# Placement and count of the PE warm-up matmuls around the RMS statistics, with a semaphore wait added in front of them

A Trainium2 kernel in raw Bass, reviewed for correctness before it was run.

## The reference

~~~python
import jax
import jax.numpy as jnp
from jax import lax
import numpy as np
D_MODEL = 1024
BATCH = 1
SEQ = 512
DEPTH = 2
CHUNK = 64
D_FF = 2816
D_CONV = 512
CONV_WIDTH = 31
GLA_HEADS = 4
GLA_DK = 64
GLA_DV = 128
D_GLA = GLA_HEADS * GLA_DV
D_MIX = D_CONV + D_GLA
GATE_RANK = 16
GATE_TAU = 16.0
N_MOD = 9
EPS = 1e-6
SPLITS = (D_CONV, 2 * D_CONV, 2 * D_CONV + GLA_HEADS * GLA_DK, 2 * D_CONV + 2 * GLA_HEADS * GLA_DK, 2 * D_CONV + 2 * GLA_HEADS * GLA_DK + D_GLA, 2 * D_CONV + 2 * GLA_HEADS * GLA_DK + 2 * D_GLA)
D_IN = SPLITS[-1] + GATE_RANK
kernel_name = 'hybrid_conformer_gla_macaron'
def rmsnorm(x, g):
    xf = x.astype(jnp.float32)
    y = xf * lax.rsqrt(jnp.mean(xf * xf, axis=-1, keepdims=True) + EPS)
    return (y * g.astype(jnp.float32)).astype(x.dtype)
def layernorm(x, g, b):
    xf = x.astype(jnp.float32)
    xc = xf - jnp.mean(xf, axis=-1, keepdims=True)
    y = xc * lax.rsqrt(jnp.mean(xc * xc, axis=-1, keepdims=True) + EPS)
    return (y * g.astype(jnp.float32) + b.astype(jnp.float32)).astype(x.dtype)
def modulate(h, shift, scale):
    return h * (1 + scale) + shift
def swiglu(h, w_in, w_out):
    gate, up = jnp.split(h @ w_in, 2, axis=-1)
    return (jax.nn.silu(gate) * up) @ w_out
def conformer_conv(a, b, w_dw, b_dw, g_ln, b_ln):
    u = a * jax.nn.sigmoid(b)
    u = jnp.pad(u, ((0, 0), (CONV_WIDTH - 1, 0), (0, 0)))
    y = lax.conv_general_dilated(u, w_dw.astype(u.dtype)[:, None, :], window_strides=(1,), padding='VALID', dimension_numbers=('NWC', 'WIO', 'NWC'), feature_group_count=D_CONV)
    return jax.nn.silu(layernorm(y + b_dw, g_ln, b_ln))
def gla(q, k, v, r, glr, w_gate_up, b_gate, g_norm):
    bsz, seq, _ = q.shape
    n = seq // CHUNK
    f32 = jnp.float32
    def heads(t, d):
        return t.astype(f32).reshape(bsz, n, CHUNK, GLA_HEADS, d).transpose(0, 3, 1, 2, 4)
    log_a = jax.nn.log_sigmoid((glr @ w_gate_up + b_gate).astype(f32)) / GATE_TAU
    qh = heads(q, GLA_DK) * (GLA_DK ** -0.5)
    kh = heads(k, GLA_DK)
    vh = heads(v, GLA_DV)
    bc = jnp.cumsum(heads(log_a, GLA_DK), axis=3)
    b_end = bc[:, :, :, -1:, :]
    q_fwd = qh * jnp.exp(bc)
    att_fwd = jnp.einsum('bhnik,bhnjk->bhnij', q_fwd, kh * jnp.exp(-bc))
    att_bwd = jnp.einsum('bhnik,bhnjk->bhnij', qh * jnp.exp(-bc), kh * jnp.exp(bc))
    tri = jnp.tril(jnp.ones((CHUNK, CHUNK), dtype=bool))
    o = jnp.einsum('bhnij,bhnjv->bhniv', jnp.where(tri, att_fwd, att_bwd), vh)
    u = jnp.einsum('bhnjk,bhnjv->bhnkv', kh * jnp.exp(b_end - bc), vh)
    g = jnp.exp(b_end[:, :, :, 0, :])
    def step(state, inp):
        g_c, u_c = inp
        return g_c[..., None] * state + u_c, state
    s0 = jnp.zeros((bsz, GLA_HEADS, GLA_DK, GLA_DV), f32)
    _, s_prev = lax.scan(step, s0, (jnp.moveaxis(g, 2, 0), jnp.moveaxis(u, 2, 0)))
    o = o + jnp.einsum('bhnik,nbhkv->bhniv', q_fwd, s_prev)
    o = o * lax.rsqrt(jnp.mean(o * o, axis=-1, keepdims=True) + EPS) * g_norm.astype(f32)[:, None, None, :]
    o = o.transpose(0, 2, 3, 1, 4).reshape(bsz, seq, D_GLA)
    return (o * jax.nn.silu(r.astype(f32))).astype(q.dtype)
def setup_inputs(seed: int = 0) -> dict:
    key = jax.random.key(seed)
    ks = jax.random.split(key, 26)
    L = DEPTH
    def nrm(k, shape, scale):
        return jax.random.normal(k, shape, jnp.float32) * scale
    return {
        'x': nrm(ks[0], (BATCH, SEQ, D_MODEL), 1.0),
        'c': nrm(ks[1], (BATCH, D_MODEL), 1.0),
        'w_ada': nrm(ks[2], (L, D_MODEL, N_MOD * D_MODEL), 0.5 * D_MODEL ** -0.5),
        'b_ada': nrm(ks[3], (L, N_MOD * D_MODEL), 0.02),
        'g_norm_ffn1': 1.0 + nrm(ks[4], (L, D_MODEL), 0.02),
        'w_ffn1_in': nrm(ks[5], (L, D_MODEL, 2 * D_FF), D_MODEL ** -0.5),
        'w_ffn1_out': nrm(ks[6], (L, D_FF, D_MODEL), D_FF ** -0.5),
        'g_norm_mix': 1.0 + nrm(ks[7], (L, D_MODEL), 0.02),
        'w_in': nrm(ks[8], (L, D_MODEL, D_IN), D_MODEL ** -0.5),
        'w_dw': nrm(ks[9], (L, CONV_WIDTH, D_CONV), CONV_WIDTH ** -0.5),
        'b_dw': nrm(ks[10], (L, D_CONV), 0.02),
        'g_conv_ln': 1.0 + nrm(ks[11], (L, D_CONV), 0.02),
        'b_conv_ln': nrm(ks[12], (L, D_CONV), 0.02),
        'w_gate_up': nrm(ks[13], (L, GATE_RANK, GLA_HEADS * GLA_DK), GATE_RANK ** -0.5),
        'b_gate': nrm(ks[14], (L, GLA_HEADS * GLA_DK), 0.02),
        'g_gla_norm': 1.0 + nrm(ks[15], (L, GLA_HEADS, GLA_DV), 0.02),
        'w_out': nrm(ks[16], (L, D_MIX, D_MODEL), D_MIX ** -0.5),
        'g_norm_ffn2': 1.0 + nrm(ks[17], (L, D_MODEL), 0.02),
        'w_ffn2_in': nrm(ks[18], (L, D_MODEL, 2 * D_FF), D_MODEL ** -0.5),
        'w_ffn2_out': nrm(ks[19], (L, D_FF, D_MODEL), D_FF ** -0.5),
        'g_norm_final': 1.0 + nrm(ks[20], (D_MODEL,), 0.02),
        'w_ada_final': nrm(ks[21], (D_MODEL, 2 * D_MODEL), 0.5 * D_MODEL ** -0.5),
        'b_ada_final': nrm(ks[22], (2 * D_MODEL,), 0.02),
    }
def reference(x, c, w_ada, b_ada, g_norm_ffn1, w_ffn1_in, w_ffn1_out, g_norm_mix, w_in, w_dw, b_dw, g_conv_ln, b_conv_ln, w_gate_up, b_gate, g_gla_norm, w_out, g_norm_ffn2, w_ffn2_in, w_ffn2_out, g_norm_final, w_ada_final, b_ada_final):
    bsz = x.shape[0]
    c_act = jax.nn.silu(c)
    for l in range(DEPTH):
        mod = (c_act @ w_ada[l] + b_ada[l]).reshape(bsz, N_MOD, 1, D_MODEL)
        h = modulate(rmsnorm(x, g_norm_ffn1[l]), mod[:, 0], mod[:, 1])
        x = x + 0.5 * mod[:, 2] * swiglu(h, w_ffn1_in[l], w_ffn1_out[l])
        h = modulate(rmsnorm(x, g_norm_mix[l]), mod[:, 3], mod[:, 4])
        a, b, q, k, v, r, glr = jnp.split(h @ w_in[l], SPLITS, axis=-1)
        y_conv = conformer_conv(a, b, w_dw[l], b_dw[l], g_conv_ln[l], b_conv_ln[l])
        y_gla = gla(q, k, v, r, glr, w_gate_up[l], b_gate[l], g_gla_norm[l])
        x = x + mod[:, 5] * (jnp.concatenate([y_conv, y_gla], axis=-1) @ w_out[l])
        h = modulate(rmsnorm(x, g_norm_ffn2[l]), mod[:, 6], mod[:, 7])
        x = x + 0.5 * mod[:, 8] * swiglu(h, w_ffn2_in[l], w_ffn2_out[l])
    fmod = (c_act @ w_ada_final + b_ada_final).reshape(bsz, 2, 1, D_MODEL)
    return modulate(rmsnorm(x, g_norm_final), fmod[:, 0], fmod[:, 1])
_drawn_inputs = setup_inputs
def setup_inputs(seed=0):
    import zlib
    import numpy as np
    out = dict(_drawn_inputs(seed))
    spreads = {}
    factors = {'g_norm_ffn1': 8.0,
     'g_norm_mix': 6.582,
     'b_dw': 53.677,
     'g_conv_ln': 64.0,
     'b_conv_ln': 64.0,
     'b_gate': 8.0,
     'g_gla_norm': 8.0,
     'g_norm_ffn2': 8.0,
     'g_norm_final': 9.134,
     'b_ada_final': 2.767}
    for name, (base, spread) in spreads.items():
        noise = np.random.default_rng([zlib.crc32(name.encode()), seed]).standard_normal(out[name].shape)
        drawn = base * np.exp(spread * noise) if base else spread * noise
        out[name] = jnp.asarray(drawn.astype(out[name].dtype))
    for name, factor in factors.items():
        out[name] = (out[name] * factor).astype(out[name].dtype)
    return out
~~~

## The kernel before

This version passed the check below.

Parts that the change does not touch are left out, as marked.

~~~python
from contextlib import ExitStack
import concourse.bass as bass
from concourse import mybir
F32 = mybir.dt.float32
F32R = mybir.dt.float32r
U32 = mybir.dt.uint32
ALU = mybir.AluOpType
ACT = mybir.ActivationFunctionType
P = 128
LAYERS = 2
D = 1024
T = 512
DK = D // P
D_FF = 2816
FK = D_FF // P
N_MOD = 9
EPS = 1e-6
HEADS = 4
CHUNK = 64
NCHUNK = T // CHUNK
TB = T // P
TAPS = 31
HEAD_TAPS = 10
CK = 4
RANK = 16
TAU = 16.0
D_IN = 2576
KU, CU = 4, 256
AHEAD = 4
BLOCKS = D_FF // CU
PAIRS = D // CU
OUT_UNITS = -(-FK // KU)
IN_UNITS = 4 * BLOCKS
FFN_UNITS = IN_UNITS + PAIRS * OUT_UNITS
ZIN_UNITS = 20
MIX_UNITS = ZIN_UNITS + 2 * PAIRS
LAYER_UNITS = 2 * FFN_UNITS + MIX_UNITS
FFN_BASE = (0, FFN_UNITS + MIX_UNITS)
MIX_BASE = FFN_UNITS
ZIN_COLS = (0, 512, 256, 768, 1024, 1280, 1536, 1792, 2048, 2304)
GLR_COL = 2560
assert IN_UNITS % AHEAD == 0 and (PAIRS * OUT_UNITS) % AHEAD == 0 and MIX_UNITS % AHEAD == 0
assert BLOCKS % 2 == 1 and OUT_UNITS * 2 % AHEAD == 0
MIX_OUT = ((0, 0), (1, 0), (0, 1), (1, 1), (2, 0), (2, 1), (3, 0), (3, 1))
ADA_PRE = 2
ADA_SLOTS = 2
ADA_IN = (BLOCKS - 1) // 2
ADA_OUT = PAIRS // 2
assert ADA_IN + 2 * ADA_OUT == N_MOD
def trunk(nc, xT, cT, w_ada, b_adaT, g_normT, w_ffn1_in, w_ffn1_out, w_in, w_glr, w_ffn2_in, w_ffn2_out, w_out,
          w_dwT, mix_colsT, w_gate_up, outT):
    ffn_in = [w.rearrange("l (c k p) n -> p (l c) k n", p=P, k=KU) for w in (w_ffn1_in, w_ffn2_in)]
    ffn_out = [w.rearrange("l (k p) n -> p (l k) n", p=P) for w in (w_ffn1_out, w_ffn2_out)]
    z_in = w_in.rearrange("l (c k p) n -> p (l c) k n", p=P, k=KU)
    y_out = w_out.rearrange("l (c k p) n -> p (l c) k n", p=P, k=KU)
    ada = w_ada.rearrange("(k p) n -> p k n", p=P)
    with ExitStack() as ctx:
        def sem(name):
            return ctx.enter_context(nc.semaphore(name))
        top = [-(-nc.sbuf_base // 64) * 64]
        def place(name, shape, dt=F32, at=None):
            size = 1
            for n in shape[1:]:
                size *= n
            size *= 4
            off = top[0] if at is None else at[0]
            (top if at is None else at)[0] = off + -(-size // 32) * 32
            return nc.alloc_sbuf_tensor_at(name, shape, dt, offset=off)
        x = place("x", [P, DK, T])
        h_hi = place("h_hi", [P, DK, T], F32R)
        h_lo = place("h_lo", [P, DK, T], F32R)
        raw = place("raw", [P, AHEAD, KU, CU])
        w_hi = place("w_hi", [P, AHEAD, KU, CU], F32R)
        w_lo = place("w_lo", [P, AHEAD, KU, CU], F32R)
        ada_raw = place("ada_raw", [P, ADA_SLOTS, D])
        ada_acc = place("ada_acc", [P, D])
        tmp = place("tmp", [P, 3, T])
        ssq = place("ssq", [P, T])
        inv = place("inv", [P, TB])
        ones = place("ones", [P, P])
        eps = place("eps", [P, 1])
        ident = place("ident", [P, P])
        mask_f = place("mask_f", [P, P])
        mask_b = place("mask_b", [P, P])
        mod = place("mod", [P, N_MOD, DK])
        b_ada = place("b_ada", [P, LAYERS * N_MOD + 2, DK])
        g_norm = place("g_norm", [P, 3 * LAYERS + 1, DK])
        gain = place("gain", [P, DK])
        gate = place("gate", [P, DK])
        c_act = place("c_act", [P, DK])
        shared = top[0]
        ffn_map = [shared]
        g_hi = place("g_hi", [P, FK, T], F32R, ffn_map)
        g_lo = place("g_lo", [P, FK, T], F32R, ffn_map)
        pre_map = [shared]
        pre = place("pre", [P, ADA_PRE, DK, D], F32, pre_map)
        mix_map = [shared]
        PAD = TAPS - 1
        glu = place("glu", [P, CK, PAD + T], F32, mix_map)
        conv = place("conv", [P, CK, T], F32, mix_map)
        bc = place("bc", [P, 2, T], F32, mix_map)
        k_bwd = place("k_bwd", [P, 2, T], F32, mix_map)
        k_fwd = place("k_fwd", [P, 2, T], F32, mix_map)
        k_end = place("k_end", [P, 2, T], F32, mix_map)
        q_fwd = place("q_fwd", [P, 2, T], F32, mix_map)
        q_bwd = place("q_bwd", [P, 2, T], F32, mix_map)
        v = place("v", [P, TB, HEADS * P], F32, mix_map)
        att = place("att", [P, HEADS, T], F32, mix_map)
        k_endT = place("k_endT", [P, 2, T], F32, mix_map)
        prod = place("prod", [P, 3, T], F32, [mix_map[0]])
        state = place("state", [P, 2, NCHUNK - 1, P], F32, mix_map)
        r_act = place("r_act", [P, HEADS, T], F32, mix_map)
        inv_o = place("inv_o", [P, HEADS, TB], F32, mix_map)
        end_exp = place("end_exp", [P, 2, NCHUNK], F32, mix_map)
        w_dw = place("w_dw", [P, CK, TAPS], F32, mix_map)
        cols = place("cols", [P, 18], F32, mix_map)
        glr_raw = place("glr_raw", [P, DK, RANK], F32, mix_map)
        glr_hi = place("glr_hi", [P, DK, RANK], F32R, mix_map)
        glr_lo = place("glr_lo", [P, DK, RANK], F32R, mix_map)
        glr = place("glr", [RANK, T], F32, mix_map)
        up_w = place("up_w", [RANK, 2 * P], F32, mix_map)
        restart = place("restart", [P, T], F32, mix_map)
        assert max(ffn_map[0], pre_map[0], mix_map[0]) <= nc.sbuf_usable_end, (ffn_map, pre_map, mix_map)
        b_dw, g_ln, b_ln, b_gate, g_gla = (cols[:, a:b] for a, b in ((0, 4), (4, 8), (8, 12), (12, 14), (14, 18)))
        bank = [ctx.enter_context(nc.psum_tensor(f"bank{i}", [P, T], F32)) for i in range(8)]
        IN_GATE, IN_UP, OUT_A, OUT_B = (0, 1), (2, 3), (4, 5), (6, 7)
        ADA_BANK_IN, ADA_BANK_OUT, STAT, SPREAD, SPARE = 6, 2, 1, 7, 0
        WARM = 4
        w_loaded = [sem(f"w_loaded{s}") for s in range(AHEAD)]
        w_round = sem("w_round")
        w_split = sem("w_split")
        w_used = sem("w_used")
        even_done = sem("even_done")
        par_loaded = sem("par_loaded")
        pre_loaded = [sem(f"pre_loaded{b}") for b in range(ADA_PRE * DK)]
        x_loaded = sem("x_loaded")
        mixp_loaded = sem("mixp_loaded")
        ada_loaded = [sem(f"ada_loaded{s}") for s in range(ADA_SLOTS)]
        ada_mac = sem("ada_mac")
        ada_sum = sem("ada_sum")
        mod_ready = sem("mod_ready")
        pre_mac = sem("pre_mac")
        c_ready = sem("c_ready")
        const_ready = sem("const_ready")
        x_ready = sem("x_ready")
        sq_ready = sem("sq_ready")
        ssq_ready = sem("ssq_ready")
        stat_ready = sem("stat_ready")
        rms_root = sem("rms_root")
        rms_step = sem("rms_step")
        spread = sem("spread")
        gain_ready = sem("gain_ready")
        xn_ready = sem("xn_ready")
        h_round = sem("h_round")
        h_ready = sem("h_ready")
        silu_done = sem("silu_done")
        g_ready = sem("g_ready")
        g_round = sem("g_round")
        g_split = sem("g_split")
        gate_ready = sem("gate_ready")
        final_ready = sem("final_ready")
        stored = sem("stored")
        built = sem("built")
        sig_done = sem("sig_done")
        glu_done = sem("glu_done")
        tap_done = {i: sem(f"tap_done{i}") for i in (0, 2, 3)}
        tap_total = {0: TAPS, 2: TAPS, 3: HEAD_TAPS}
        pair_sum = sem("pair_sum")
        sq_sum = sem("sq_sum")
        prod_ready = sem("prod_ready")
        PROD = (TAPS, TAPS - HEAD_TAPS)
        pool_tap = sem("pool_tap")
        glrw_round = sem("glrw_round")
        glrw_split = sem("glrw_split")
        glr_done = sem("glr_done")
        glr_out = sem("glr_out")
        z_done = sem("z_done")
        soft = sem("soft")
        logsig = sem("logsig")
        scanned = sem("scanned")
        diff = sem("diff")
        exps = sem("exps")
        qk_done = sem("qk_done")
        v_out = sem("v_out")
        r_out = sem("r_out")
        att_mm = sem("att_mm")
        att_sel = sem("att_sel")
        kT_mm = sem("kT_mm")
        kT_out = sem("kT_out")
        u_mm = sem("u_mm")
        st = sem("st")
        o_mm = sem("o_mm")
        o_sq = sem("o_sq")
        o_gated = sem("o_gated")
        oss_mm = sem("oss_mm")
        o_root = sem("o_root")
        o_inv = sem("o_inv")
        o_spread = sem("o_spread")
        o_norm = sem("o_norm")
        y_round = sem("y_round")
        y_ready = sem("y_ready")
        mean_mm = sem("mean_mm")
        centred = sem("centred")
        c_sq = sem("c_sq")
        var_mm = sem("var_mm")
        ln_root = sem("ln_root")
        ln_inv = sem("ln_inv")
        ln_spread = sem("ln_spread")
        ln_done = sem("ln_done")
        c_act_done = sem("c_act_done")
        POOL_TAPS = sum(PROD) - 1
        BUILDS = 4
        CONSTS = 11
        def o_square(h):
            return (q_bwd if h < 2 else k_fwd)[:, h % 2, :]
        def o_tile(h):
            return (k_bwd if h < 2 else k_end)[:, h % 2, :]
        block = ctx.enter_context(nc.Block())
        @block.sync
        def _(sp):
            sp.dma_start(c_act[:], cT).then_inc(par_loaded, 16)
            sp.dma_start(b_ada[:], b_adaT).then_inc(par_loaded, 16)
            sp.dma_start(g_norm[:], g_normT).then_inc(par_loaded, 16)
            sp.dma_start(x[:], xT.rearrange("(k p) t -> p k t", p=P)).then_inc(x_loaded, 16)
            for b in range(ADA_PRE):
                for k in range(DK):
                    sp.dma_start(pre[:, b, k, :], ada[:, k, b * D:(b + 1) * D]).then_inc(pre_loaded[b * DK + k], 16)
            def load(unit, slot, src, tiles=KU):
                sp.wait_ge(w_split, unit + 1)
                sp.dma_start(raw[:, slot, 0:tiles, :], src).then_inc(w_loaded[slot], 16)
            def load_block(l, f, base, b, s):
                for half in range(2):
                    for c in range(2):
                        load(base + 4 * b + 2 * half + c, (s + 2 * half + c) % AHEAD,
                             ffn_in[f][:, 2 * l + c, :, bass.ds(b * CU + half * D_FF, CU)])
            def load_ffn(l, f):
                base = l * LAYER_UNITS + FFN_BASE[f]
                load_block(l, f, base, 0, 0)
                with sp.Fori(0, (BLOCKS - 1) // 2) as j:
                    for i in range(2):
                        load_block(l, f, base, 2 * j + 1 + i, 0)
                with sp.Fori(0, PAIRS // 2) as j:
                    for i in range(2):
                        for n in range(OUT_UNITS):
                            tiles = min(KU, FK - n * KU)
                            q = i * OUT_UNITS + n
                            load(base + IN_UNITS + j * 2 * OUT_UNITS + q, q % AHEAD,
                                 ffn_out[f][:, bass.ds(l * FK + n * KU, tiles), bass.ds((2 * j + i) * CU, CU)], tiles)
            with sp.Fori(0, LAYERS) as l:
                load_ffn(l, 0)
                base = l * LAYER_UNITS + MIX_BASE
                for n, col in enumerate(ZIN_COLS):
                    for c in range(2):
                        load(base + 2 * n + c, (2 * n + c) % AHEAD, z_in[:, 2 * l + c, :, col:col + CU])
                for n, (p_, c) in enumerate(MIX_OUT):
                    load(base + ZIN_UNITS + n, n % AHEAD, y_out[:, 2 * l + c, :, p_ * CU:(p_ + 1) * CU])
                load_ffn(l, 1)
            load_block(0, 0, LAYERS * LAYER_UNITS, 0, 0)
            for k in range(DK):
                sp.wait_ge(final_ready, k + 1)
                sp.dma_start(outT[k * P:(k + 1) * P, :], x[:, k, :]).then_inc(stored, 16)
            sp.wait_ge(stored, 16 * DK)
        @block.gpsimd
        def _(pool):
            def load_ada(blk):
                for k in range(DK):
                    pool.wait_ge(ada_mac, (blk - ADA_PRE) * DK + k + 1)
                    pool.dma_start(ada_raw[:, k % ADA_SLOTS, :],
                                   ada[:, k, bass.ds(blk * D, D)]).then_inc(ada_loaded[k % ADA_SLOTS], 16)
            pool.memset(eps[:], EPS).then_inc(const_ready, 1)
            pool.memset(ones[:], 1.0).then_inc(const_ready, 1)
            pool.memset(mask_f[:], 1.0).then_inc(const_ready, 1)
            pool.memset(mask_b[:], 1.0).then_inc(const_ready, 1)
            pool.memset(ident[:], 0.0).then_inc(const_ready, 1)
            pool.wait_ge(const_ready, 5)
            pool.affine_select(out=ident[:], in_=ident[:], compare_op=ALU.not_equal, fill=1.0, base=0,
                               pattern=[[-1, P]], channel_multiplier=1).then_inc(const_ready, 1)
            pool.affine_select(out=mask_f[:], in_=mask_f[:], compare_op=ALU.is_ge, fill=0.0, base=0,
                               pattern=[[1, P]], channel_multiplier=-1).then_inc(const_ready, 1)
            pool.affine_select(out=mask_b[:], in_=mask_b[:], compare_op=ALU.is_ge, fill=0.0, base=-1,
                               pattern=[[-1, P]], channel_multiplier=1).then_inc(const_ready, 1)
            pool.wait_ge(const_ready, 8)
            pool.memset(mask_f[0:CHUNK, CHUNK:P], 0.0).then_inc(const_ready, 1)
            pool.memset(mask_b[CHUNK:P, 0:CHUNK], 0.0).then_inc(const_ready, 1)
            pool.memset(mask_b[0:CHUNK, CHUNK:P], 0.0).then_inc(const_ready, 1)
            with pool.Fori(0, LAYERS) as l:
                with pool.Fori(0, ADA_IN) as j:
                    load_ada(l * N_MOD + j + ADA_PRE)
                with pool.Fori(0, ADA_OUT) as j:
                    load_ada(l * N_MOD + j + (ADA_PRE + ADA_IN))
                pool.wait_ge(w_used, l * LAYER_UNITS + MIX_BASE)
                pool.dma_start(w_dw[:], w_dwT[:, bass.ds(l, 1), :, :].rearrange("p l c t -> p (l c) t")).then_inc(mixp_loaded, 16)
                pool.dma_start(cols[:], mix_colsT[:, bass.ds(l, 1), :].rearrange("p l c -> p (l c)")).then_inc(mixp_loaded, 16)
                pool.dma_start(glr_raw[:], w_glr[:, bass.ds(l * DK, DK), :]).then_inc(mixp_loaded, 16)
                pool.dma_start(up_w[:], w_gate_up[:, bass.ds(l, 1), :].rearrange("r l c -> r (l c)")).then_inc(mixp_loaded, 16)
                pool.memset(glu[:, :, 0:PAD], 0.0).then_inc(built, 1)
                pool.memset(att[:], 0.0).then_inc(built, 1)
                by_chunk = restart[:].rearrange("p (c j) -> p c j", j=CHUNK)
                pool.memset(by_chunk[:, :, 0:1], 0.0).then_inc(built, 1)
                pool.memset(by_chunk[:, :, 1:CHUNK], 1.0).then_inc(built, 1)
                for a in range(POOL_TAPS):
                    pool.wait_ge(prod_ready, l * sum(PROD) + a + 2)
                    if a == TAPS - 1:
                        pool.wait_ge(tap_done[3], l * HEAD_TAPS + HEAD_TAPS)
                    if a:
                        pool.wait_ge(pool_tap, l * POOL_TAPS + a)
                    i = 1 if a < TAPS - 1 else 3
                    pool.tensor_tensor(conv[:, i, :], conv[:, i, :], prod[:, a % 3, :], ALU.add).then_inc(pool_tap, 1)
                with pool.Fori(0, ADA_OUT) as j:
                    load_ada(l * N_MOD + j + (ADA_PRE + ADA_IN + ADA_OUT))
        @block.tensor
        def _(pe):
            def three(out, a_hi, a_lo, b_hi, b_lo, first, last):
                nc.tensor.matmul(out, a_hi, b_hi, start=first, stop=False)
                nc.tensor.matmul(out, a_hi, b_lo, start=False, stop=False)
                return nc.tensor.matmul(out, a_lo, b_hi, start=False, stop=last)
            def unit(u, slot, banks, rhs_hi, rhs_lo, k0, total):
                pe.wait_ge(w_split, u + 1 + AHEAD)
                for k in range(KU):
                    for m in range(2):
                        mm = three(bank[banks[m]][:], w_hi[:, slot, k, m * P:(m + 1) * P], w_lo[:, slot, k, m * P:(m + 1) * P],
                                   rhs_hi[:, k0 + k, :], rhs_lo[:, k0 + k, :], k0 + k == 0, k0 + k == total - 1)
                mm.then_inc(w_used, 1)
            def unit_as_ready(u, slot, banks, rhs_hi, rhs_lo, k0, total, rounded, split, at, tiles=KU,
                              ends_pair=False):
                pe.wait_ge(w_split, u + 1 + AHEAD)
                for k in range(tiles):
                    first, last = k0 + k == 0, k0 + k == total - 1
                    w = [(w_hi[:, slot, k, m * P:(m + 1) * P], w_lo[:, slot, k, m * P:(m + 1) * P]) for m in range(2)]
                    pe.wait_ge(rounded, at + k + 1)
                    for m in range(2):
                        nc.tensor.matmul(bank[banks[m]][:], w[m][0], rhs_hi[:, k0 + k, :], start=first, stop=False)
                        nc.tensor.matmul(bank[banks[m]][:], w[m][1], rhs_hi[:, k0 + k, :], start=False, stop=False)
                    pe.wait_ge(split, at + k + 1)
                    for m in range(2):
                        mm = nc.tensor.matmul(bank[banks[m]][:], w[m][0], rhs_lo[:, k0 + k, :], start=False, stop=last)
                        if ends_pair and k == tiles - 1 and m == 0:
                            mm.then_inc(even_done, 1)
                mm.then_inc(w_used, 1)
            def unit_by_tile(u, slot, banks, rhs_hi, rhs_lo, k0, tiles=KU):
                pe.wait_ge(w_split, u + 1 + AHEAD)
                for m in range(2):
                    for k in range(tiles):
                        mm = three(bank[banks[m]][:], w_hi[:, slot, k, m * P:(m + 1) * P], w_lo[:, slot, k, m * P:(m + 1) * P],
                                   rhs_hi[:, k0 + k, :], rhs_lo[:, k0 + k, :], False, k == tiles - 1)
                    if m == 0:
                        mm.then_inc(even_done, 1)
                mm.then_inc(w_used, 1)
            def ada_flush(blk, into):
                pe.wait_ge(ada_mac, (blk - ADA_PRE + 1) * DK + ADA_SLOTS)
                pe.wait_ge(mod_ready, blk)
                for n in range(DK):
                    mm = nc.tensor.matmul(bank[into][:, n:n + 1], ada_acc[:, n * P:(n + 1) * P], ones[:, 0:1],
                                          start=True, stop=True)
                mm.then_inc(ada_sum, 1)
            def column_sums(into, col, src, first, last):
                for b in range(TB):
                    mm = nc.tensor.matmul(bank[into][:, col + b:col + b + 1], src[:, b * P:(b + 1) * P], ones[:, 0:1],
                                          start=first and b == 0, stop=last, skip_group_check=True)
                return mm
            def along_tokens(into, column):
                for b in range(TB):
                    mm = nc.tensor.matmul(bank[into][:, b * P:(b + 1) * P], column[:, b:b + 1].to_broadcast([P, P]),
                                          ident[:], start=True, stop=True)
                return mm
            def keep_warm(count):
                for _ in range(count):
                    nc.tensor.matmul(bank[SPARE][:, 0:P], ones[:], ones[:], start=True, stop=True)
            def stat(n):
                pe.wait_ge(ssq_ready, (n + 1) * DK)
                column_sums(STAT, 0, ssq, True, False)
                pe.wait_ge(sq_ready, (n + 1) * DK)
                column_sums(STAT, 0, tmp[:, 1, :], False, True).then_inc(stat_ready, 1)
                keep_warm(WARM)
                pe.wait_ge(rms_step, n + 1)
                along_tokens(SPREAD, inv).then_inc(spread, 1)
                keep_warm(WARM)
            def ffn(l, f):
                n = l * 3 + 2 * f
                base = l * LAYER_UNITS + FFN_BASE[f]
                done = (l * 2 + f) * FK
                stat(n)
                def in_block(b, first):
                    if not first:
                        pe.wait_ge(silu_done, done + 2 * b)
                    for c in range(2):
                        if first:
                            unit_as_ready(base + c, c, IN_GATE, h_hi, h_lo, c * KU, DK, h_round, h_ready, n * DK + c * KU)
                        else:
                            unit(base + 4 * b + c, c, IN_GATE, h_hi, h_lo, c * KU, DK)
                    if not first:
                        pe.wait_ge(g_ready, done + 2 * b)
                    for c in range(2):
                        unit(base + 4 * b + 2 + c, 2 + c, IN_UP, h_hi, h_lo, c * KU, DK)
                in_block(0, True)
                with pe.Fori(0, (BLOCKS - 1) // 2) as j:
                    for i in range(2):
                        in_block(2 * j + 1 + i, False)
                    if f == 0:
                        ada_flush(l * N_MOD + j + ADA_PRE, ADA_BANK_IN)
                with pe.Fori(0, PAIRS // 2) as j:
                    for i in range(2):
                        banks = (OUT_A, OUT_B)[i]
                        pe.wait_ge(x_ready, l * 3 * DK + 2 * f * DK + 4 * j + 2 * i + DK - 2)
                        if i == 1:
                            pe.wait_ge(mod_ready, l * N_MOD + ADA_PRE + ADA_IN + f * ADA_OUT)
                        for m in range(OUT_UNITS):
                            q = i * OUT_UNITS + m
                            u, slot = base + IN_UNITS + j * 2 * OUT_UNITS + q, q % AHEAD
                            if i == 0:
                                pe.wait_ge(g_split, done + min(m * KU + KU, FK))
                            if m == OUT_UNITS - 1:
                                unit_by_tile(u, slot, banks, g_hi, g_lo, m * KU, FK - m * KU)
                            else:
                                unit(u, slot, banks, g_hi, g_lo, m * KU, FK)
                    ada_flush(l * N_MOD + j + ADA_PRE + ADA_IN + f * ADA_OUT, ADA_BANK_OUT)
            def mixer(l):
                n = l * 3 + 1
                base = l * LAYER_UNITS + MIX_BASE
                stat(n)
                for c in range(2):
                    unit_as_ready(base + c, c, (0, 1), h_hi, h_lo, c * KU, DK, h_round, h_ready, n * DK + c * KU)
                for i in range(1, 4):
                    for c in range(2):
                        unit(base + 2 * i + c, (2 * i + c) % AHEAD, (2 * i, 2 * i + 1), h_hi, h_lo, c * KU, DK)
                pe.wait_ge(glrw_split, l + 1)
                pe.wait_ge(glu_done, l * CK + 2)
                for k in range(DK):
                    mm = three(bank[0][0:RANK, :], glr_hi[:, k, :], glr_lo[:, k, :], h_hi[:, k, :], h_lo[:, k, :],
                               k == 0, k == DK - 1)
                mm.then_inc(glr_done, 1)
                for c in range(2):
                    unit(base + 8 + c, c, (2, 3), h_hi, h_lo, c * KU, DK)
                pe.wait_ge(glr_out, l + 1)
                for t in range(2):
                    mm = nc.tensor.matmul(bank[t][:], up_w[:, t * P:(t + 1) * P], glr[:], start=True, stop=True)
                    mm.then_inc(z_done, 1)
                pe.wait_ge(glu_done, l * CK + CK)
                for c in range(2):
                    unit(base + 10 + c, 2 + c, (4, 5), h_hi, h_lo, c * KU, DK)
                pe.wait_ge(soft, l * 8 + 2)
                vbank = (6, 7, 0, 1)
                for half in range(2):
                    for c in range(2):
                        pe.wait_ge(w_split, base + 12 + 2 * half + c + 1 + AHEAD)
                        slot = 2 * half + c
                        for tb in range(TB):
                            for k in range(KU):
                                kk = c * KU + k
                                mm = three(bank[vbank[tb]][:, half * CU:(half + 1) * CU],
                                           h_hi[:, kk, tb * P:(tb + 1) * P], h_lo[:, kk, tb * P:(tb + 1) * P],
                                           w_hi[:, slot, k, :], w_lo[:, slot, k, :], kk == 0, kk == DK - 1)
                        mm.then_inc(w_used, 1)
                pe.wait_ge(qk_done, l * 10 + 10)
                for t in range(2):
                    for b in range(TB):
                        mm = nc.tensor.transpose(bank[4 + t][:, b * P:(b + 1) * P], k_end[:, t, b * P:(b + 1) * P], ident[:])
                    mm.then_inc(kT_mm, 1)
                for c in range(2):
                    unit(base + 16 + c, c, (2, 3), h_hi, h_lo, c * KU, DK)
                def scores(h):
                    t, s = h // 2, h % 2
                    rows = slice(CHUNK * s, CHUNK * s + CHUNK)
                    fwd, bwd = (6, 7) if s == 0 else (0, 1)
                    for kk, qq, into in ((k_fwd, q_fwd, fwd), (k_bwd, q_bwd, bwd)):
                        for b in range(TB):
                            mm = nc.tensor.matmul(bank[into][:, b * P:(b + 1) * P], kk[rows, t, b * P:(b + 1) * P],
                                                  qq[rows, t, b * P:(b + 1) * P], start=True, stop=True)
                    mm.then_inc(att_mm, 1)
                pe.wait_ge(v_out, l * TB + TB)
                scores(0)
                scores(1)
                pe.wait_ge(kT_out, l * 2 + 2)
                unit(base + 18, 2, (4, 5), h_hi, h_lo, 0, DK)
                pe.wait_ge(att_sel, l * 8 + 4)
                scores(2)
                scores(3)
                unit(base + 19, 3, (4, 5), h_hi, h_lo, KU, DK)
                pe.wait_ge(r_out, l * HEADS + 2)
                pe.wait_ge(pair_sum, l + 1)
                nc.tensor.matmul(bank[2][:], ones[:], tmp[:, 0, :], start=True, stop=False)
                pe.wait_ge(tap_done[2], (l + 1) * TAPS)
                nc.tensor.matmul(bank[2][:], ones[:], conv[:, 2, :], start=False, stop=False)
                pe.wait_ge(pool_tap, (l + 1) * POOL_TAPS)
                nc.tensor.matmul(bank[2][:], ones[:], conv[:, 3, :], start=False, stop=True).then_inc(mean_mm, 1)
                def within(h):
                    for b in range(TB):
                        nc.tensor.matmul(bank[h][:, b * P:(b + 1) * P], v[:, b, h * P:(h + 1) * P],
                                         att[:, h, b * P:(b + 1) * P], start=b == 0, stop=False, skip_group_check=True)
                def from_states(h):
                    t, s = h // 2, h % 2
                    rows = slice(CHUNK * s, CHUNK * s + CHUNK)
                    pe.wait_ge(st, (l * 2 + t + 1) * (NCHUNK - 1))
                    for c in range(1, NCHUNK):
                        mm = nc.tensor.matmul(bank[h][:, c * CHUNK:(c + 1) * CHUNK], state[rows, t, c - 1, :],
                                              q_fwd[rows, t, c * CHUNK:(c + 1) * CHUNK], start=False, stop=c == NCHUNK - 1,
                                              skip_group_check=True)
                    mm.then_inc(o_mm, 1)
                pe.wait_ge(att_sel, l * 8 + 8)
                pe.wait_ge(r_out, l * HEADS + HEADS)
                within(0)
                within(1)
                for t in range(2):
                    for odd in range(2):
                        for s in range(2):
                            for b in range(TB - odd):
                                rows = slice(CHUNK * odd, CHUNK * odd + CHUNK)
                                mm = nc.tensor.matmul(
                                    bank[6 - 2 * t + odd][CHUNK * s:CHUNK * s + CHUNK, b * P:(b + 1) * P],
                                    k_endT[rows, t, b * P + CHUNK * s:b * P + CHUNK * s + CHUNK],
                                    v[rows, b, (2 * t + s) * P:(2 * t + s + 1) * P], start=True, stop=True)
                    mm.then_inc(u_mm, 1)
                pe.wait_ge(sq_sum, l * 2 + 2)
                column_sums(3, 0, glu[:, 0, PAD:PAD + T], True, False)
                pe.wait_ge(c_sq, l * CK + CK)
                column_sums(3, 0, glu[:, 3, PAD:PAD + T], False, True).then_inc(var_mm, 1)
                from_states(0)
                pe.wait_ge(ln_inv, l + 1)
                along_tokens(3, inv).then_inc(ln_spread, 1)
                from_states(1)
                within(2)
                from_states(2)
                pe.wait_ge(ln_done, l * CK + CK)
                within(3)
                from_states(3)
                out = base + ZIN_UNITS
                pe.wait_ge(y_ready, l * DK + CK)
                unit(out, 0, (4, 5), h_hi, h_lo, 0, DK)
                pe.wait_ge(o_gated, l * HEADS + 1)
                for h in range(HEADS):
                    pe.wait_ge(o_sq, l * HEADS + h + 1)
                    mm = column_sums(0, h * TB, o_square(h), h == 0, h == HEADS - 1)
                mm.then_inc(oss_mm, 1)
                pe.wait_ge(w_split, out + 1 + 1 + AHEAD)
                def conv_half(k):
                    for m in range(2):
                        mm = three(bank[6 + m][:], w_hi[:, 1, k, m * P:(m + 1) * P], w_lo[:, 1, k, m * P:(m + 1) * P],
                                   h_hi[:, k, :], h_lo[:, k, :], k == 0, False)
                    return mm
                conv_half(0)
                conv_half(1)
                pe.wait_ge(o_inv, l + 1)
                pe.wait_ge(o_gated, l * HEADS + HEADS)
                for h in range(HEADS):
                    along_tokens(h, inv_o[:, h, :]).then_inc(o_spread, 1)
                conv_half(2)
                conv_half(3).then_inc(w_used, 1)
# ... lines 548 to 569 left out
        def _(act):
# ... lines 571 to 585 left out
            def square(m, slot, updates, sums):
                act.wait_ge(x_ready, updates + m + 1)
                act.wait_ge(ssq_ready, sums + m)
                nc.scalar.activation(tmp[:, slot, :], x[:, bass.ds(m, 1), :].rearrange("p k t -> p (k t)"),
# ... lines 590 to 767 left out
        def _(dve):
# ... lines 769 to 816 left out
            def update(m, b, gate_col):
                xm = x[:, bass.ds(m, 1), :].rearrange("p k t -> p (k t)")
                nc.vector.scalar_tensor_tensor(xm, bank[b][:], gate_col, xm, ALU.mult, ALU.add).then_inc(x_ready, 1)
            def ffn(l, f):
                n = l * 3 + 2 * f
# ... lines 822 to 1030 left out
            nc.vector.memset(ssq[:], 0.0).then_inc(ada_mac, ADA_SLOTS)
            nc.vector.memset(gain[:, 0:1], 0.0).then_inc(x_ready, DK)
            nc.vector.memset(tmp[:, 1, :], 0.0).then_inc(w_split, AHEAD)
            dve.wait_ge(ada_mac, ADA_SLOTS)
# ... lines 1035 to 1064 left out
def kernel(**inputs):
# ... lines 1066 to 1070 left out
    L = LAYERS
# ... lines 1072 to 1091 left out
    for name, z in laid.items():
        z = np.ascontiguousarray(z)
        arrays[f"in_{name}"] = z
        args.append(nc.dram_tensor(f"in_{name}", z.shape, mb.dt.from_np(z.dtype), kind="ExternalInput").ap())
    args.append(nc.dram_tensor("out_T", (D, T), F32, kind="ExternalOutput").ap())
# ... lines 1097 to 1100 left out
~~~

## The change

The change keeps the PE array busy across the norm statistics between two sub-layers, so that its clock does not fall back while ACT and DVE finish the residual updates and the squares. `WARM` becomes a triple: four dummy matmuls before the column sums, three while the root is computed, and six after the spread. The first group is meant to start while the last residual updates are still in progress. A wait on `x_ready` holds it back until bank 0, the spare bank, is free of earlier readers.

~~~diff
--- before.py
+++ after.py
@@ -124,9 +124,9 @@
         b_dw, g_ln, b_ln, b_gate, g_gla = (cols[:, a:b] for a, b in ((0, 4), (4, 8), (8, 12), (12, 14), (14, 18)))
         bank = [ctx.enter_context(nc.psum_tensor(f"bank{i}", [P, T], F32)) for i in range(8)]
         IN_GATE, IN_UP, OUT_A, OUT_B = (0, 1), (2, 3), (4, 5), (6, 7)
         ADA_BANK_IN, ADA_BANK_OUT, STAT, SPREAD, SPARE = 6, 2, 1, 7, 0
-        WARM = 4
+        WARM = (4, 3, 6)
         w_loaded = [sem(f"w_loaded{s}") for s in range(AHEAD)]
         w_round = sem("w_round")
         w_split = sem("w_split")
         w_used = sem("w_used")
@@ -366,16 +366,18 @@
             def keep_warm(count):
                 for _ in range(count):
                     nc.tensor.matmul(bank[SPARE][:, 0:P], ones[:], ones[:], start=True, stop=True)
             def stat(n):
+                pe.wait_ge(x_ready, (n + 1) * DK + DK - 2)
+                keep_warm(WARM[0])
                 pe.wait_ge(ssq_ready, (n + 1) * DK)
                 column_sums(STAT, 0, ssq, True, False)
                 pe.wait_ge(sq_ready, (n + 1) * DK)
                 column_sums(STAT, 0, tmp[:, 1, :], False, True).then_inc(stat_ready, 1)
-                keep_warm(WARM)
+                keep_warm(WARM[1])
                 pe.wait_ge(rms_step, n + 1)
                 along_tokens(SPREAD, inv).then_inc(spread, 1)
-                keep_warm(WARM)
+                keep_warm(WARM[2])
             def ffn(l, f):
                 n = l * 3 + 2 * f
                 base = l * LAYER_UNITS + FFN_BASE[f]
                 done = (l * 2 + f) * FK
~~~

## The check

The check is the build for the chip, then a run in the instruction-level simulator with its race detector on. The run must end, and the outputs must be finite and agree with the reference within bounds. The ways it can end:

A. it passes
B. a data race: two accesses to the same memory (SBUF, PSUM or DRAM) that nothing orders, a PSUM bank conflict among them
C. a semaphore race: a wait that different increments can meet, or an increment or clear that is not ordered with a wait and can change what the wait sees
D. deadlock or hang: instructions wait on each other for ever, whether the build finds the cycle, the simulator stops, or the run times out
E. NaN or inf turns up in an output or on the way
F. wrong values: finite, but they differ from the reference by more than the check allows
G. a read of memory that was never written or still holds another tile's data, or an access out of bounds
H. the build refuses the kernel: no space, an operand or instruction that the hardware rules do not allow, or a check of the builder such as low-precision accumulation
I. the chip stops the program with an error

## The review, before the run

**The new wait, `pe.wait_ge(x_ready, (n + 1) * DK + DK - 2)`.** This is the only new ordering in the change, so the count has to be exact.

Two kinds of increment are visible. The prologue gives `nc.vector.memset(gain[:, 0:1], 0.0).then_inc(x_ready, DK)`, which is 8. After that, `update(m, b, gate_col)` gives 1 per residual tile, so 8 per sub-layer.

`stat(n)` runs after n complete sub-layers: `n = l * 3 + 2 * f` for an FFN, `n = l * 3 + 1` for the mixer. On entry the counter can reach at most DK + n*DK = (n + 1)*DK.

The unchanged FFN output wait confirms this base: `l * 3 * DK + 2 * f * DK + 4 * j + 2 * i + DK - 2`.
- With l = f = 0, pairs 0 to 3 wait for 6, 8, 10 and 12.
- Pair 2 reuses `OUT_A` and needs the two updates of pair 0, so 8 + 2 = 10.
- That is exact only if the counter stands at 8 when the first output phase starts. At 16, all four waits would be empty.
- For f = 1 the base is 3*DK after the first FFN and the mixer, which fits the same rule.

The new wait asks for (n + 2)*DK - 2:
- n = 0: wants 14, available 8.
- n = 1: wants 22, available 16.
- n = 6, if the final norm also uses `stat`: wants 62, while the whole run produces 8 + 6*8 = 56.

"All but the last two updates" would be (n + 1)*DK - 2, or 6 at n = 0. The added expression is one whole sub-layer too high.

**Can anything supply the missing six?** At `stat(0)` the next `x_ready` increments come from `update` in the first FFN. It reads the output banks 4 to 7, which PE fills only after this `stat`. PE executes in order and is stopped at the wait, before `stat_ready` is incremented.

DVE and ACT then lack `stat_ready`, and no `h_round` or `h_ready` follows for this norm. SP fills its four slots and stops on `w_split`. GpSimd's loads stop once `ada_mac` no longer advances. This is a closed cycle on the first call, with no timing dependence. An `x_ready` increment in the omitted lines could break it, but it would also make the FFN output waits empty.

**Bank 0 (`SPARE`), supposing the count were right.**
- After an FFN, bank 0 was last a gate bank. The `g_split` waits of the output phase cover its readers.
- After the mixer, the omitted output code may use banks 0 and 1 for a late pair. A threshold two updates short of complete would protect that pair only if it is not the last. The present threshold is stricter, so no PSUM collision arises here.
- The later two groups still follow `ssq_ready` and `sq_ready`, as before.

**STAT and SPREAD.** Banks 1 and 7 keep their waits. The column sums and `then_inc(stat_ready, 1)` are in the same order.

**Operands.** `ones` is read by the warm-up and already read by the column sums. Moving the reads earlier could matter only at n = 0, if the PE prologue did not wait for `const_ready`. The ada sums use `ones` as well, so this looks safe.

**Builder.** `WARM` is now a tuple and every visible caller indexes it. A caller left in the omitted PE lines would break at `range(count)`, but the change would then have had to touch it. The dummy matmuls are `[P, P]` with `start=True, stop=True`, as before.

**Numerics.** Nothing reads the dummy results, and the counts 4, 3 and 6 change no value.

**Least trusted place:** the threshold of the new `x_ready` wait, already at n = 0.

Chances: A 4%, B 2%, C 1%, D 90%, E 0.5%, F 0.5%, G 0.5%, H 1%, I 0.5%.

Forecast: D.

## The result

The version deadlocked.

~~~text
DeadlockException: Deadlock detected!
simulate(): machine quiescent with 42 timeline(s) still parked — deadlock:
  core 0 I-1594: parked on DeviceAcquire { device: Engine { engine: PE, component: WAIT_STAGE }, role: OTHER, parts: DeviceParts { mask: 65535, mode: 0 } }
  core 0 I-1594: parked on SemWait { wait: SyncWait { sync_type: semaphore, id: 135, ant_name: Some("x_ready"), wait_mode: sem_ge_reg, wait_value: None, wait_reg: Some("PE_tmp_1591") }, receive_overhead_ns: 29 }
  core 0 I-1595: parked on DeviceAcquire { device: Engine { engine: PE, component: WAIT_STAGE }, role: OTHER, parts: DeviceParts { mask: 65535, mode: 0 } }
  core 0 I-1596: parked on DeviceAcquire { device: Engine { engine: PE, component: WAIT_STAGE }, role: OTHER, parts: DeviceParts { mask: 65535, mode: 0 } }
  core 0 I-1597: parked on DeviceAcquire { device: Engine { engine: PE, component: WAIT_STAGE }, role: OTHER, parts: DeviceParts { mask: 65535, mode: 0 } }
  core 0 I-1599: parked on DeviceAcquire { device: Engine { engine: PE, component: WAIT_STAGE }, role: OTHER, parts: DeviceParts { mask: 65535, mode: 0 } }
  core 0 I-1600: parked on DeviceAcquire { device: Engine { engine: PE, component: WAIT_STAGE }, role: OTHER, parts: DeviceParts { mask: 65535, mode: 0 } }
  core 0 I-1601: parked on DeviceAcquire { device: Engine { engine: PE, component: WAIT_STAGE }, role: OTHER, parts: DeviceParts { mask: 65535, mode: 0 } }
  core 0 I-1602: parked on DeviceAcquire { device: Engine { engine: PE, component: WAIT_STAGE }, role: OTHER, parts: DeviceParts { mask: 65535, mode: 0 } }
  core 0 I-1604: parked on DeviceAcquire { device: Engine { engine: PE, component: ISSUE_QUEUE }, role: OTHER, parts: DeviceParts { mask: 65535, mode: 0 } }
  core 0 I-4465: parked on SemWait { wait: SyncWait { sync_type: semaphore, id: 138, ant_name: Some("stat_ready"), wait_mode: sem_ge_reg, wait_value: None, wait_reg: Some("Activation_tmp_4462") }, receive_overhead_ns: 8 }
  core 0 I-5917: parked on SemWait { wait: SyncWait { sync_type: semaphore, id: 139, ant_name: Some("rms_root"), wait_mode: sem_ge_reg, wait_value: None, wait_reg: Some("DVE_tmp_5914") }, receive_overhead_ns: 7 }
  core 0 I-5919: parked on DeviceAcquire { device: Engine { engine: DVE, component: WAIT_STAGE }, role: OTHER, parts: DeviceParts { mask: 65535, mode: 0 } }
  core 0 I-7712: parked on SemWait { wait: SyncWait { sync_type: semaphore, id: 105, ant_name: Some("w_split"), wait_mode: sem_ge_reg, wait_value: None, wait_reg: Some("SP_tmp_219") }, receive_overhead_ns: 0 }
[cut]
~~~

## The repair

A later version passed the same check. Against the failing version:

~~~diff
--- before.py
+++ after.py
@@ -361,19 +361,19 @@
             def along_tokens(into, column):
                 for b in range(TB):
                     mm = nc.tensor.matmul(bank[into][:, b * P:(b + 1) * P], column[:, b:b + 1].to_broadcast([P, P]),
                                           ident[:], start=True, stop=True)
                 return mm
             def keep_warm(count):
                 for _ in range(count):
                     nc.tensor.matmul(bank[SPARE][:, 0:P], ones[:], ones[:], start=True, stop=True)
             def stat(n):
-                pe.wait_ge(x_ready, (n + 1) * DK + DK - 2)
+                pe.wait_ge(x_ready, n * DK + DK - 2)
                 keep_warm(WARM[0])
                 pe.wait_ge(ssq_ready, (n + 1) * DK)
                 column_sums(STAT, 0, ssq, True, False)
                 pe.wait_ge(sq_ready, (n + 1) * DK)
                 column_sums(STAT, 0, tmp[:, 1, :], False, True).then_inc(stat_ready, 1)
                 keep_warm(WARM[1])
                 pe.wait_ge(rms_step, n + 1)
                 along_tokens(SPREAD, inv).then_inc(spread, 1)
                 keep_warm(WARM[2])
~~~

## Why

**The fault.** The first line of the new `stat(n)` asks for more than the counter can hold at that point:

`pe.wait_ge(x_ready, (n + 1) * DK + DK - 2)`

With DK = 8 this is 8n + 14.

**What the counter can reach.** The visible increments of `x_ready` are two. The prologue gives 8 (`nc.vector.memset(gain[:, 0:1], 0.0).then_inc(x_ready, DK)`), and each `update` gives 1. Eight residual tiles per sub-layer make 8(n + 1) when `stat(n)` is entered with n sub-layers behind it. The wait is six higher for every n: 14 against 8 at n = 0, 22 against 16 at n = 1.

The unchanged FFN wait `l * 3 * DK + 2 * f * DK + 4 * j + 2 * i + DK - 2` counts from the same base. It starts at 6 for l = f = j = i = 0. The prologue's 8 is already in that DK, and the added line counts it a second time.

**The cycle, in code order.**
- PE: `ffn(l, 0)` calls `stat(n)` before any of its weight units. In `stat`, the `x_ready` wait stands before the column sums, before `.then_inc(stat_ready, 1)`, and before every matmul of the sub-layer.
- The missing increments come from `update`, which reads `bank[b]`. For this sub-layer the output matmuls that fill those banks are later in the same PE stream.

So PE waits for an `update` that needs matmuls PE has not reached.

**The message.** PE's I-1594 is parked on `x_ready`, and PE's next listed instructions are parked for the wait stage and the issue queue behind it. ACT is parked on `stat_ready`, which PE has not raised. DVE is parked on `rms_root`; by name this is ACT's step after `stat_ready`, but the lines are left out. SP is parked on `w_split`, in its weight loads.

The wait value is in a register and is not printed. The FFN output phase also waits on `x_ready`, and those waits passed in the earlier version. ACT stopped at `stat_ready` fits the wait in `stat`. By the arithmetic, the first call with n = 0 cannot get through.

**The repair.** One line changes, to `pe.wait_ge(x_ready, n * DK + DK - 2)`, that is 8n + 6. It is two below the total that the prologue and the earlier sub-layers supply:
- n = 0: 6 against 8, already met.
- n = 1: 14 against 16.
- n = 5: 46 against 48.

Every increment it needs now comes from the prologue or from an `update` whose matmuls are earlier in the PE stream, so the cycle is gone. This is a cure of the wait, and the repaired version passed the whole check with the race detector on.

The triple `WARM = (4, 3, 6)` and the extra `keep_warm(WARM[0])` are untouched by the repair, so they had no part in the deadlock.

**Not settled.** The message does not print the trip or the counter value. The list is cut, so GpSimd's state is not seen. Whether a final norm also calls `stat` is in left-out lines; if it does, 54 against 56 would hold. Why a threshold two updates short is safe for bank 0 after the mixer is not readable from the visible lines; the passing run reports no race there.

## On a chip

Yes, it would hang on a chip as well: the wait can never be met by the increments shown, and the timing of the engines plays no part in that. This rests on the code and on the Trainium skill's page "Debugging Trainium Hangs", which lists unsatisfiable semaphore waits as a cause of kernel hangs; no chip run is shown.

## The review in hindsight

The forecast was right. The deciding step compared the new threshold with the counter on entry to `stat(n)`: "n = 0: wants 14, available 8." The base was checked against the unchanged FFN output waits, which would all have been empty had the counter stood at 16. The review then asked whether any later `update` could supply the missing six, and found that all of them lie behind PE's own stopped stream. It also named the expected form, "(n + 1)*DK - 2", which equals the repair's `n * DK + DK - 2`.

One detail is loose. The review says "DVE and ACT then lack `stat_ready`". The tool shows only ACT parked there; DVE is parked on `rms_root`, one link further along. The cycle is the same.

The doubt about bank 0 after the mixer, at a threshold two updates short, was rightly left conditional. The repaired version uses exactly that threshold and passed.

## What to carry to other kernels

When a change adds a wait on a counter that is already in use, work out the counter's value at that point for the first trip, with the prologue's increments included once. Check the base against an older wait on the same semaphore that is known to pass. Then check that no increment the wait needs depends on work placed after it in the waiting engine's own stream; if the producer of a needed increment needs a later instruction of that engine, the wait never ends.
